# A change to a kernel

A Trainium2 kernel in raw Bass. Each change is traced through the code before it is run; then its result is given, and at the end why.

## The inputs

From the reference program:

~~~python
D_MODEL = 1024
BATCH = 1
SEQ = 256
DEPTH = 2
N_A_LAYERS = DEPTH // 2
N_B_LAYERS = DEPTH - N_A_LAYERS
N_DENSE_LAYERS = (DEPTH + 1) // 2
N_MOE_LAYERS = DEPTH // 2
A_HEADS = 8
A_HEAD_DIM = D_MODEL // A_HEADS
A_WIDTH = A_HEADS * A_HEAD_DIM
A_CHUNK = 32
B_HEADS = 16
B_KV_HEADS = 4
B_GROUP = B_HEADS // B_KV_HEADS
B_HEAD_DIM = D_MODEL // B_HEADS
CMP_BLOCK = 32
CMP_STRIDE = 16
CMP_HIDDEN = 256
SEL_BLOCK = 32
N_SELECT = 8
WINDOW = 512
Q_BLOCK = 64
N_BRANCH = 3
D_FF = 2816
N_EXPERTS = 8
TOP_K = 2
D_FF_EXPERT = 3584
NORM_EPS = 1e-6
SEL_BIG = 1e9
TINY = 1e-30
kernel_name = "yoco_hgrn2_nsa_moe_trunk"
_drawn_inputs = setup_inputs
def setup_inputs(seed: int = 0) -> dict:
    key = jax.random.key(seed)
    ks = jax.random.split(key, 25)
    dh = B_HEAD_DIM
    kv_cols = 6 * B_KV_HEADS * dh
    nsa_cols = B_HEADS * dh + N_BRANCH * B_HEADS
    return {
        "x": _normal(ks[0], (BATCH, SEQ, D_MODEL), 1.0),
        "norm_mix": 1.0 + _normal(ks[1], (DEPTH, D_MODEL), 0.02),
        "norm_ffn": 1.0 + _normal(ks[2], (DEPTH, D_MODEL), 0.02),
        "hgrn_w_in": _normal(ks[3], (N_A_LAYERS, D_MODEL, 4 * A_WIDTH), D_MODEL ** -0.5),
        "hgrn_w_out": _normal(ks[4], (N_A_LAYERS, A_WIDTH, D_MODEL), A_WIDTH ** -0.5),
        "hgrn_g_norm": 1.0 + _normal(ks[5], (N_A_LAYERS, A_HEAD_DIM), 0.02),
        "hgrn_lb_logits": _normal(ks[6], (N_A_LAYERS, A_WIDTH), 0.5),
        "kv_norm": 1.0 + _normal(ks[7], (D_MODEL,), 0.02),
        "kv_w": _normal(ks[8], (D_MODEL, kv_cols), D_MODEL ** -0.5),
        "cmp_pos_k": _normal(ks[9], (CMP_BLOCK, dh), 0.1),
        "cmp_w1_k": _normal(ks[10], (CMP_BLOCK * dh, CMP_HIDDEN), (CMP_BLOCK * dh) ** -0.5),
        "cmp_w2_k": _normal(ks[11], (CMP_HIDDEN, dh), CMP_HIDDEN ** -0.5),
        "cmp_pos_v": _normal(ks[12], (CMP_BLOCK, dh), 0.1),
        "cmp_w1_v": _normal(ks[13], (CMP_BLOCK * dh, CMP_HIDDEN), (CMP_BLOCK * dh) ** -0.5),
        "cmp_w2_v": _normal(ks[14], (CMP_HIDDEN, dh), CMP_HIDDEN ** -0.5),
        "k_norm": 1.0 + _normal(ks[15], (N_BRANCH, dh), 0.02),
        "nsa_w_in": _normal(ks[16], (N_B_LAYERS, D_MODEL, nsa_cols), D_MODEL ** -0.5),
        "nsa_w_out": _normal(ks[17], (N_B_LAYERS, B_HEADS * dh, D_MODEL), (B_HEADS * dh) ** -0.5),
        "nsa_q_norm": 1.0 + _normal(ks[18], (N_B_LAYERS, dh), 0.02),
        "ffn_w_gu": _normal(ks[19], (N_DENSE_LAYERS, D_MODEL, 2 * D_FF), D_MODEL ** -0.5),
        "ffn_w_down": _normal(ks[20], (N_DENSE_LAYERS, D_FF, D_MODEL), D_FF ** -0.5),
        "moe_router": _normal(ks[21], (N_MOE_LAYERS, D_MODEL, N_EXPERTS), D_MODEL ** -0.5),
        "moe_w_gu": _normal(ks[22], (N_MOE_LAYERS, N_EXPERTS, D_MODEL, 2 * D_FF_EXPERT), D_MODEL ** -0.5),
        "moe_w_down": _normal(ks[23], (N_MOE_LAYERS, N_EXPERTS, D_FF_EXPERT, D_MODEL), D_FF_EXPERT ** -0.5),
    }
def setup_inputs(seed=0):
    import zlib
    import numpy as np
    out = dict(_drawn_inputs(seed))
    spreads = {}
    factors = {'hgrn_g_norm': 3.165,
     'kv_norm': 5.166,
     'cmp_pos_k': 5.886,
     'k_norm': 4.073,
     'nsa_q_norm': 8.0,
     'cmp_pos_v': 7.895}
    for name, (base, spread) in spreads.items():
        noise = np.random.default_rng([zlib.crc32(name.encode()), seed]).standard_normal(out[name].shape)
        drawn = base * np.exp(spread * noise) if base else spread * noise
        out[name] = __import__('jax').numpy.asarray(drawn.astype(out[name].dtype))
    for name, factor in factors.items():
        out[name] = (out[name] * factor).astype(out[name].dtype)
    return out
~~~

## The kernel

This version passes the check below. Parts that the changes do not touch are left out, as marked.

~~~python
from contextlib import ExitStack
import concourse.bass as bass
import numpy as np
from concourse import mybir
F32 = mybir.dt.float32
F32R = mybir.dt.float32r
BF16 = mybir.dt.bfloat16
U8 = mybir.dt.uint8
I32 = mybir.dt.int32
ALU = mybir.AluOpType
ACT = mybir.ActivationFunctionType
AX = mybir.AxisListType
P = 128
T, D = 256, 1024
TB, KD = T // P, D // P
NH_A, DH_A = 8, 128
NH, NG, GRP, DH = 16, 4, 4, 64
DA = DH + 2
FF, FFE, NE = 2816, 3584, 8
CB, CS, NCMP, CH = 32, 16, 15, 256
EPS, TINY, NEG = 1e-6, 1e-30, -1e30
SLOTS = 7
ARENA = 16384
ITEM = 4096
N_HGRN_IN, N_HGRN_OUT, N_GU, N_DOWN, N_KV, N_CMP, N_Q, N_OUT = 8, 2, 11, 6, 3, 2, 2, 2
I_HOUT = N_HGRN_IN
I_GU = I_HOUT + N_HGRN_OUT
I_DOWN = I_GU + N_GU
I_KV = I_DOWN + N_DOWN
I_CMP = I_KV + N_KV
# ... lines 31 to 37 stand in the diff
N_PLACE = ((6, 0), (6, 2), (0, 0), (0, 2), (1, 0), (1, 2), (6, 0))
N_PLACE_FREE = (2, 2, 4, 4, 6, 6, 4)
KV_BANK = (4, 5, 6, 7, 0, 1)
KT_BANK = (6, 7, 0, 1)
Q_BANK = (0, 1, 6, 7)
QT_BANK = ((4, 5), (2, 3), (4, 5), (4, 5))
UNITS = 12
OUT_BANK = (0, 1, 4, 5)
DOWN_BANK = (6, 7, 2, 3)
GROUPS = (3, 2, 3, 3, 3, 2, 4, 2)
RANK = (0, 6, 2, 3, 4, 5, 1, 7)
LAST = NE - 1
BEFORE = tuple(sum(GROUPS[:p]) for p in range(NE + 1))
CAPS = tuple(32 * g for g in GROUPS)
BASE = tuple(32 * g for g in BEFORE[:NE])
MAIN = 32 * BEFORE[NE]
SPILL_G = 3
SPILL_Y = (6, 7, 0)
SPILL = T - min(CAPS)
SPILLS = NE * SPILL // (32 * SPILL_G)
ZEROS = (BASE[LAST], NE * SPILL)
WIDE = (384, 512)
COLS = (0, 4 * WIDE[0])
DEEP = (WIDE[0] // 32, WIDE[1] // 32)
PHASES = ((0, 0), (0, 1), (1, 0), (1, 1))
FIRST = (0, 8, 16, 24, 32, 38)
# ... lines 64 to 69 stand in the diff
C_KPOS = C_QPOS + TB * NH * 2
C_CMASK = C_KPOS + TB * 2
C_CPOS = C_CMASK + TB * 32
C_TIE = C_CPOS + 2
C_HALF = C_TIE + 64
C_EKEY = C_HALF + 8
C_TBL = C_EKEY + NE
C_ONE = C_TBL + 4 * NE
C_FOLD = C_ONE + 1
C_ALL = C_FOLD + NG * NCMP
LEVELS = [0, 1, 2, 4, 8, 16, 32, 64, 128]
MLEV = 8
G_MIX0, G_MIX1, G_FFN0, G_FFN1, G_KV, G_HG = 0, 8, 16, 24, 32, 40
R_GAIN = 41
G_ROWS = 48
GQ, GK = 0, 1
def constants():
    f = np.zeros((P, C_ALL), np.float32)
    p = np.arange(P)
    f[:, C_ID:C_ID + P] = np.eye(P)
    f[:, C_IOTA:C_IOTA + P] = p
    f[:, C_TRI:C_TRI + P] = p[:, None] < p[None, :]
    f[:, C_ONE] = 1.0
    f[:, C_FOLD:C_FOLD + NG * NCMP] = p[:, None] % DH == np.arange(NG * NCMP)[None, :]
    slope = np.array([2.0 ** (-8.0 * (h + 1) / NH) for h in range(NH)], np.float32)
    for tb in range(TB):
        t = (tb * P + p).astype(np.float32)
        for h in range(NH):
            f[:, C_QPOS + (tb * NH + h) * 2] = -slope[h] * t
            f[:, C_QPOS + (tb * NH + h) * 2 + 1] = slope[h]
        f[:, C_KPOS + tb * 2] = 1.0
        f[:, C_KPOS + tb * 2 + 1] = t
        for c in range(32):
            seen = (t >= c * CS + CB - 1) & (c < NCMP)
            f[:, C_CMASK + tb * 32 + c] = np.where(seen, 0.0, NEG)
    f[:, C_CPOS] = 1.0
    f[:, C_CPOS + 1] = (p % 32) * CS + CB - 1
    f[:, C_TIE:C_TIE + 64] = (np.arange(8)[None, :] < np.arange(8)[:, None]).reshape(1, 64)
    f[:, C_HALF:C_HALF + 8] = -0.5
    f[:, C_EKEY:C_EKEY + NE] = [1e6] + [NE - 1 - e for e in range(1, NE)]
    for q in range(NE):
        f[:, C_TBL + q] = BASE[q]
        f[:, C_TBL + NE + q] = CAPS[q]
        f[:, C_TBL + 3 * NE + q] = RANK[q]
        f[:, C_TBL + 2 * NE + q] = MAIN + SPILL * q - CAPS[q] - BASE[q]
    m = np.zeros((P, MLEV, P), np.float32)
    s, t = p[:, None], p[None, :]
    for n, lev in enumerate(LEVELS[:MLEV]):
        if lev == 0:
            m[:, n] = s == t
        else:
            m[:, n] = (s // (2 * lev) == t // (2 * lev)) & (s % (2 * lev) < lev) & (t % (2 * lev) >= lev)
    causal = np.where(s >= t, 0.0, NEG)
    return f, np.concatenate([m.reshape(P, MLEV * P), causal], 1).astype(np.float32)
class Steps:
    def __init__(self, eng, sem):
        self.eng, self.sem, self.n, self.loop = eng, sem, 0, None
    def __call__(self, ins):
        self.n += 1
        ins.then_inc(self.sem, 1)
        self.eng.wait_ge(self.sem, self.n if self.loop is None else self.loop + self.n)
def trunk(nc, x, norm_mix, norm_ffn, hgrn_w_in, hgrn_w_out, hgrn_g_norm, kv_norm, kv_w,
          cmp_pos_k, cmp_w1_k, cmp_w2_k, cmp_pos_v, cmp_w1_v, cmp_w2_v, k_norm,
          nsa_w_in, nsa_w_out, nsa_q_norm, ffn_w_gu, ffn_w_down, moe_router, moe_w_gu, moe_w_down,
          const_f32, const_masks, out):
    with ExitStack() as ctx:
        def sb(name, shape, dt=F32):
            return ctx.enter_context(nc.sbuf_tensor(name, shape, dt))
        def sem(name):
            return ctx.enter_context(nc.semaphore(name))
        at0 = -(-nc.sbuf_base // 32) * 32
        ring = sb("ring", [P, SLOTS, ITEM])
        h = sb("h", [P, TB, D])
        at_xs = -(-nc.sbuf_base // 32) * 32
        xs = sb("xs", [P, TB, D])
        at_xT = -(-nc.sbuf_base // 32) * 32
        xT = sb("xT", [P, KD, T])
        cf = sb("cf", [P, C_ALL])
        cu = sb("cu", [P, MLEV, P], U8)
        cb = sb("cb", [P, 4 * P + 1], BF16)
        sel_b = sb("sel_b", [P, (TB + 1) * NE], BF16)
        gain = sb("gain", [P, 56])
        gnar = sb("gnar", [P, 4])
        small = sb("small", [P, 512])
        at_arena = -(-nc.sbuf_base // 32) * 32
        arena = sb("arena", [P, ARENA])
        bank = ctx.enter_context(nc.psum_tensor("bank", [P, 8, 512], F32))
        class Area:
            def __init__(self, at=0):
                self.at = at
            def __call__(self, *dims):
                n = int(np.prod(dims))
                v = arena[:, self.at:self.at + n]
                self.at += n
                assert self.at <= ARENA, self.at
                if len(dims) == 1:
                    return v
                names = "abcd"[:len(dims)]
                kw = {names[i]: dims[i] for i in range(1, len(dims))}
                return v.rearrange(f"p ({' '.join(names)}) -> p {' '.join(names)}", **kw)
        def over(name, shape, at):
            return nc.alloc_sbuf_tensor_at(name, shape, F32R, offset=at)
# ... lines 172 to 184 stand in the diff
        def part_before(n):
            home, first, last = places[n]
            there = [m for m in range(max(0, n - 40), n) if places[m][0] == home and places[m][1] < last and first < places[m][2]]
            return max(there + [n - RAWS]) if there or n >= RAWS else None
        ring_lo = [over(f"ring_lo{n}", [P, ITEM], at0 + 4 * n * ITEM) for n in range(SLOTS)]
        f_xhi, f_xlo = over("f_xhi", [P, KD, T], at_xs), over("f_xlo", [P, KD, T], at_xT)
        f_hlo, f_hhi = over("f_hlo", [P, 2 * N_GU, T], at_arena), over("f_hhi", [P, 2 * N_GU, T], at_arena + 4 * (2 * N_GU * T + 2048))
        f_whi = [over(f"f_whi{n}", [P, QUART], at_arena + 4 * (ARENA - (n + 1) * QUART)) for n in range(F_PARTS)]
        assert 4 * N_GU * T + 2048 + F_PARTS * QUART <= ARENA
        n_arena = [over(f"n_arena{n}", [P, QUART], at_arena + 4 * at) for n, at in enumerate((5632, 6656, 9600, 10624))]
        n_xhi, n_xlo = over("n_xhi", [P, KD, T], at_arena), over("n_xlo", [P, KD, T], at_arena + 4 * 2048)
        q_xhi = ring_lo[6][:, 2 * QUART:4 * QUART].rearrange("p (k t) -> p k t", k=KD)
        q_xlo = ring_lo[0][:, 0:2 * QUART].rearrange("p (k t) -> p k t", k=KD)
        ident = cf[:, C_ID:C_ID + P]
        A = Area()
        a_q, a_k, a_c = A(NH_A, T), A(NH_A, T), A(NH_A, T)
        a_x, a_ql, a_kl = A(NH_A, T), A(NH_A, T), A(NH_A, T)
        a_st = A(2, TB, 4, P)
        a_v = A(TB, D)
        a_so = xT[:, 0:4, :].rearrange("p k t -> p (k t)").rearrange("p (g j t) -> p g j t", g=2, j=4)
        a_sg = ring[:, 5, 0:TB * D].rearrange("p (b n) -> p b n", b=TB)
        o_xhi, o_xlo = over("o_xhi", [P, KD, T], at_arena + 4 * 4 * 2048), over("o_xlo", [P, KD, T], at_arena)
        a_on = arena[:, 3 * 2048:4 * 2048].rearrange("p (b n) -> p b n", b=TB)
        a_sq = arena[:, 5 * 2048:6 * 2048].rearrange("p (b n) -> p b n", b=4)
        A = Area(2 * N_GU * T)
        f_sl = A(4, 256)
        f_hm = A(2, TB, 256)
        A = Area()
        b_xk = A(KD, T)
        b_qT = A(NH, T)
        b_kT = A(2, NG, T)
        b_v = A(2, TB, NG * DH)
        b_kc = A(P)
        b_vc = A(NG, DH)
        b_cS = arena[:, A.at:A.at + 4 * P].rearrange("p (j t) -> p j t", j=4)
        b_cin = A(TB * D)[:, 0:CB * NG * NCMP].rearrange("p (j g c) -> p j g c", g=NG, c=NCMP)
        b_gate = A(TB, 48)
        U = A.at
        b_aug = A(2, 8, DA)
        b_sq = A(512)
        b_cT = A(NG, T)
        b_raw = xs
        b_w2 = A(2, 2, DH)
        b_pos = A(P)
        b_posT = A(CB)
        b_hid = A(2, 2, P)
        b_hs = b_cT.rearrange("p g t -> p (g t)")[:, 0:2 * CH].rearrange("p (k c) -> p k c", k=2)
        b_kca = A(DA)
        b_wg = A(KD, 48)
        b_p = b_xk.rearrange("p k t -> p (k t)").rearrange("p (u n) -> p u n", u=2)
        A = Area(U + 2 * 8 * DA + 512)
        b_pT = A(2, 8, P)
        b_cp = A(NH, 32)
        b_cpT = A(4, P)
        A = Area()
        m_sel, m_cnt, m_lg, m_ranks, m_row = A(TB + 1, NE), A(TB, NE), A(TB, NE), A(TB + 1, NE), A(TB, NE)
        m_pos, m_all = m_ranks[:, 0:TB, :], m_ranks[:, TB, :]
        m_cmp, m_cmp2 = A(TB, NE, NE), A(TB, NE, NE)
        m_one, m_two, m_pick = A(2, TB, NE), A(2, TB, NE), A(2, TB)
        m_wt = A(2, TB)
        m_wr = A(KD, NE)
        m_P = A(TB, CAPS[0])
        m_key, m_at, m_Q, m_order = A(NE), A(NE), A(NE, NE), A(NE)
        m_tab3, m_tab = A(3, NE, NE), A(3, NE)
        m_spilt, m_jump, m_e = A(TB, NE), A(TB, NE), A(TB, NE)
        m_ov, m_in, m_good, m_last, m_mix, m_over, m_to = (A(2, TB) for _ in range(7))
        m_r7, m_w7 = A(TB), A(TB)
        m_PW = A(TB, 2, 4, 32)
        m_PT = A(2, T)
        m_x = A(4, 256)
        m_sl = A(4, 512)
        assert A.at <= 6144
        m_rT = arena[:, 6144:6144 + KD * T].rearrange("p (k t) -> p k t", k=KD)
        A = Area(8192)
        m_t = A(4, DEEP[0], 32), A(4, DEEP[1], 32)
        m_y = A(4, 256)
        A = Area(14848)
        m_h = A(2, 512)
# ... lines 263 to 268 stand in the diff
        m_exp = sb("m_exp", [P, NE], I32)
        b_zero = arena[:, U + 4096:U + 4096 + 512]
        x_rows = nc.dram_tensor("x_rows", [MAIN + NE * SPILL, D], F32, kind="Internal").ap()
        y_rows, z_rows = (nc.dram_tensor(name, [zero + 1, D], F32, kind="Internal").ap()
                          for name, zero in zip(("y_rows", "z_rows"), ZEROS))
        slot_full = [sem(f"slot_full{s}") for s in range(SLOTS)]
        q_used, q_hi, q_lo, f_x_ok, f_h_ok = (sem(n) for n in ("q_used", "q_hi", "q_lo", "f_x_ok", "f_h_ok"))
        x_in, const_in, gain_in, misc_in, wr_in = (sem(n) for n in ("x_in", "const_in", "gain_in", "misc_in", "wr_in"))
        gains_ps, gains_ok = sem("gains_ps"), sem("gains_ok")
        h_ready = sem("h_ready")
        ss_ready, rs_ready, xs_ready = sem("ss_ready"), sem("rs_ready"), sem("xs_ready")
        xT_ps, xT_dve, xT_act = sem("xT_ps"), sem("xT_dve"), sem("xT_act")
        proj_ready, f_logged, f_taken, key_ok, qv_taken = (
            sem(n) for n in ("proj_ready", "f_logged", "f_taken", "key_ok", "qv_taken"))
        dist_ready, fac_ready, ops_ready, pair_ps, pair_taken, zeroed = (
            sem(n) for n in ("dist_ready", "fac_ready", "ops_ready", "pair_ps", "pair_taken", "zeroed"))
        o_ps, osq_ready, oss_ready, ors_ready, on_ready, oT_ps, oT_act = (
            sem(n) for n in ("o_ps", "osq_ready", "oss_ready", "ors_ready", "on_ready", "oT_ps", "oT_act"))
        sg_ready, res_ps, oT_lo = sem("sg_ready"), sem("res_ps"), sem("oT_lo")
        v_hi, v_lo = sem("v_hi"), sem("v_lo")
        gu_ps, sl_ready, hm_ready, hT_ps, hT_ready = (
            sem(n) for n in ("gu_ps", "sl_ready", "hm_ready", "hT_ps", "hT_ready"))
        n3_ps, n3_dve, n3_act = (sem(n) for n in ("n3_ps", "n3_dve", "n3_act"))
        kv_ps, kv_sq, kv_ss, kv_rs, kv_norm_ok, kv_raw = (
            sem(n) for n in ("kv_ps", "kv_sq", "kv_ss", "kv_rs", "kv_norm_ok", "kv_raw"))
        kT_ps, kT_ready, cT_ps, cT_ready, cin_ready, hid_ps, hs_ready, hsT_ps, hid_ready, kvc_ps, kvc_ready = (
            sem(n) for n in ("kT_ps", "kT_ready", "cT_ps", "cT_ready", "cin_ready", "hid_ps", "hs_ready", "hsT_ps", "hid_ready", "kvc_ps", "kvc_ready"))
        kc_ss, kc_rs, kca_ready, kcT_ps, kcT_ready, pos_ps, pos_ready = (
            sem(n) for n in ("kc_ss", "kc_rs", "kca_ready", "kcT_ps", "kcT_ready", "pos_ps", "pos_ready"))
        gate_ps, gate_exp = sem("gate_ps"), sem("gate_exp")
        q_ps, q_sq, q_ss, q_rs, qa_ready, qT_ps, qT_ready = (
            sem(n) for n in ("q_ps", "q_sq", "q_ss", "q_rs", "qa_ready", "qT_ps", "qT_ready"))
        cs_ps, cs_shift, cs_exp, cs_taken, cp_ready, cpT_ps, cpT_ready = (
            sem(n) for n in ("cs_ps", "cs_shift", "cs_exp", "cs_taken", "cp_ready", "cpT_ps", "cpT_ready"))
        cs_out, csT_ps, heads_ps = sem("cs_out"), sem("csT_ps"), sem("heads_ps")
        s_ps, max_ready, p_ready, n_ready, pT_ps, pT_dve, pT_act, av_ps, heads_ok = (
            sem(n) for n in ("s_ps", "max_ready", "p_ready", "n_ready", "pT_ps", "pT_dve", "pT_act", "av_ps", "heads_ok"))
# ... lines 306 to 312 stand in the diff
        e_ps, e_sl, e_h, e_t, y_ps, y_ready, y_out = (
            sem(n) for n in ("e_ps", "e_sl", "e_h", "e_t", "y_ps", "y_ready", "y_out"))
        y_got = [sem(f"y_got{tb}") for tb in range(TB)]
        PT_ready, sc_taken = (
            sem(n) for n in ("PT_ready", "sc_taken"))
        out_done = sem("out_done")
        dve_step, act_step, pool_step = sem("dve_step"), sem("act_step"), sem("pool_step")
        init_ok, masks_ok, neg_ok = sem("init_ok"), sem("masks_ok"), sem("neg_ok")
        S_SS, S_MS, S_RS = 0, 8, 16
        S_O = 32
        S_K = 96
        S_Q = 160
        S_C = 272
        S_CM = 288
        S_A = 400
        S_L = 456
        S_NEG = 450
        block = ctx.enter_context(nc.Block())
        def unit(u):
            return (0, u, None) if u < NG else (1, (u - NG) // 2, (u - NG) % 2)
        def score_banks(u):
            return bank[:, 2 * (u % 2):2 * (u % 2) + 2, :]
        def score_rows(u):
            w = P if u < NG else T
            return score_banks(u).rearrange("p b (n t) -> p (b n) t", t=w), 1024 // w, w
        def heads_bank(g):
            return bank[:, 6 + g % 2, 0:256]
        def inverse(i, tb):
            at = S_SS + 3 * (2 * i + tb) + 2
            return small[:, at:at + 1]
        def slot(i):
            return ring[:, i % SLOTS, :]
        def halves(v, m):
            return v.rearrange("p n t -> p (n t)").rearrange("p (b w m) -> p b w m", w=2, m=m)
        def full(i):
            return 32 * (i // SLOTS + 1)
        def quarter_used(d):
            n, a = divmod(d, 4)
            if n < N_GU:
                return (gu_ps, 2 * n + 2) if a == 3 else (q_used, 3 * n + a + 1)
            return q_used, 3 * N_GU + d - 4 * N_GU + 1
        def quarter(d):
            s, a = (I_GU + d // 4) % SLOTS, slice(QUART * (d % 4), QUART * (d % 4) + QUART)
            return ring[:, s, a], ring_lo[s][:, a]
        def n_item(s):
            return I_KV + s // 4 if s < 4 * N_KV else I_Q + s // 4 - N_KV
        def n_quarter(s):
            i, a = n_item(s) % SLOTS, slice(QUART * (s % 4), QUART * (s % 4) + QUART)
            return ring[:, i, a], ring_lo[i][:, a]
        def n_high(s):
            if s < 6:
                return (n_arena[0:2] + f_whi[0:2] + n_arena[2:4])[s][:, :]
            i, a = N_PLACE[s // 2 - 3]
# ... lines 366 to 375 left out
        def v_quarter(s):
            i, a = (4 + s // 4) % SLOTS, slice(QUART * (s % 4), QUART * (s % 4) + QUART)
# ... lines 378 to 422 left out
        def ends_phase(s):
            return s + 1 in FIRST[1:5] or s + 1 == N_PART
        def part_used(n):
            p, s = divmod(n, N_PART)
            if s + 1 == N_PART:
# ... lines 428 to 430 left out
            return w_free, (N_PART - 5) * p + sum(not ends_phase(q) for q in range(s + 1))
        E_ALL, T_ALL, F_ALL, S_ALL = 4 * BEFORE[NE], 2 * BEFORE[NE], (N_PART - 5) * NE, BEFORE[NE]
        Y_SENT = 64 * LAST
        @block.sync
        def _(sp):
            sp.dma_start(h[:, 0, :], x[0, 0:P, :]).then_inc(x_in, 16)
            sp.dma_start(h[:, 1, :], x[0, P:T, :]).then_inc(x_in, 16)
            i = 0
            def load(parts):
                nonlocal i
                if i >= SLOTS:
                    sp.wait_ge(*left(i - SLOTS))
                for dst, src in parts:
                    sp.dma_start(dst, src).then_inc(slot_full[i % SLOTS], 16)
                i += 1
            def columns(w, c0):
                dst = slot(i).rearrange("p (k c) -> p k c", k=KD)
                src = w[:, c0:c0 + 512].rearrange("(k p) c -> p k c", p=P)
                return [(dst[:, 4 * a:4 * a + 4, :], src[:, 4 * a:4 * a + 4, :]) for a in range(2)]
            w = hgrn_w_in[0]
            for part in (1, 0, 2, 3):
                for c in range(2):
                    load(columns(w, part * D + c * 512))
            for c in range(2):
                load(columns(hgrn_w_out[0], c * 512))
            for n in range(N_GU):
                dst = slot(i).rearrange("p (k g c) -> p k g c", k=KD, g=2)
                load([(dst[:, :, g, :], ffn_w_gu[0, :, g * FF + n * 256:g * FF + (n + 1) * 256]
                       .rearrange("(k p) c -> p k c", p=P)) for g in range(2)])
            for n in range(N_DOWN):
                b = min(4, FF // P - 4 * n)
                dst = slot(i).rearrange("p (b c) -> p b c", b=4)
                src = ffn_w_down[0, 4 * n * P:(4 * n + b) * P, :].rearrange("(b p) c -> p b c", p=P)
                load([(dst[:, 0:b, 512 * a:512 * a + 512], src[:, :, 512 * a:512 * a + 512]) for a in range(2)])
            for c in range(N_KV):
                load(columns(kv_w, c * 512))
            for a in range(N_CMP):
                dst = slot(i).rearrange("p (j c) -> p j c", j=16)
                load([(dst[DH * kv:DH * kv + DH, :, :],
                       w1[a * 16 * DH:(a + 1) * 16 * DH, :].rearrange("(j d) c -> d j c", d=DH))
                      for kv, w1 in enumerate((cmp_w1_k, cmp_w1_v))])
            for c in range(N_Q):
                load(columns(nsa_w_in[0], c * 512))
            sp.wait_ge(zero_made, 1)
            for a in range(2):
                sp.dma_start(x_rows[0:MAIN, :].rearrange("(n p) c -> p n c", n=8)[:, :, 512 * a:512 * a + 512],
                             b_zero[0:MAIN // 8, :].unsqueeze(1).broadcast_to([MAIN // 8, 8, 512])).then_inc(rows_zero, 16)
            for rows, zero in zip((y_rows, z_rows), ZEROS):
                sp.dma_start(rows[zero:zero + 1, :].rearrange("p (a c) -> p a c", a=2),
                             b_zero[0:1, :].unsqueeze(1).broadcast_to([1, 2, 512])).then_inc(rows_zero, 16)
            for c in range(N_OUT):
                load(columns(nsa_w_out[0], c * 512))
            assert i == I_MOE
            def weights(dst, s, e):
                ph, n = phase_of(s)
                if ph < 4:
                    c, up = PHASES[ph]
                    c0 = up * FFE + COLS[c]
                    src = moe_w_gu[0, bass.ds(e, 1), :, c0:c0 + 4 * WIDE[c]].rearrange("o (p k) c -> p (o k) c", k=KD)
                    return sp.dma_start(dst[:, 0:4 * WIDE[c]], src[:, n, :])
                c = ph - 4
                src = moe_w_down[0, bass.ds(e, 1), COLS[c]:COLS[c] + P * DEEP[c], :].rearrange(
                    "o (p b) c -> p (o b) c", b=DEEP[c])
# ... lines 494 to 510 stand in the diff
                weights(ring_part(n), s, e).then_inc(part_full[n % RAWS], 16)
            sp.wait_ge(route_ready, 2)
            most = sp.value_load(flag[0:1, 0:1], min_val=0, max_val=T)
            with sp.If(most > 0):
                sp.wait_ge(y_ps, BEFORE[NE])
                for i in range(SPILLS):
                    p = i * NE // SPILLS
                    e = sp.value_load(m_exp[0:1, p:p + 1], min_val=0, max_val=NE - 1)
                    for s in range(N_PART):
                        ph, n = phase_of(s)
                        if n == 0 and 1 <= ph <= 4:
                            sp.wait_ge(e_ps, E_ALL + 4 * SPILL_G * i + SPILL_G * ph)
                        if n == 0 and ph == 5:
                            sp.wait_ge(w_free, F_ALL + i + 1)
                        if n == 0 and ph == 0 and i:
                            sp.wait_ge(y_ps, BEFORE[NE] + SPILL_G * i)
                        weights(spill_part(n), s, e).then_inc(spill_full, 16)
                sp.wait_ge(h_ready, 13)
            for j in range(4):
                tb, half = divmod(j, 2)
                sp.wait_ge(sc_taken, j + 1)
                sp.dma_start(out[0, P * tb:P * tb + P, 512 * half:512 * half + 512],
                             h[:, tb, 512 * half:512 * half + 512]).then_inc(out_done, 16)
            sp.wait_ge(out_done, 64)
        @block.gpsimd
        def _(pool):
            step = Steps(pool, pool_step)
            pool.dma_start(cf[:], const_f32).then_inc(const_in, 16)
            masks = arena[:, 2048:2048 + (MLEV + 1) * P]
            pool.wait_ge(const_in, 16)
            def inverse_rms(sums, n, width, got, count, told):
                pool.wait_ge(got, count)
                mean = small[:, sums + n:sums + 2 * n]
                step(pool.tensor_scalar(mean, small[:, sums:sums + n], 1.0 / width, EPS, ALU.mult, ALU.add))
                pool.tensor_tensor(small[:, sums + 2 * n:sums + 3 * n], mean,
                                   cf[:, C_HALF:C_HALF + n], ALU.pow).then_inc(told, 1)
            def norm(i):
                for tb in range(TB):
                    inverse_rms(S_SS + 3 * (2 * i + tb), 1, D, ss_ready, 2 * i + tb + 1, rs_ready)
            pool.dma_start(masks, const_masks).then_inc(const_in, 16)
            norm(0)
            pool.wait_ge(const_in, 32)
            pool.tensor_copy(cu[:].rearrange("p m t -> p (m t)"), masks[:, 0:MLEV * P]).then_inc(masks_ok, 1)
            pool.tensor_copy(cb[:, 0:P], cf[:, C_ID:C_ID + P]).then_inc(masks_ok, 1)
            pool.memset(cb[:, P:2 * P], 0.0).then_inc(masks_ok, 1)
            pool.tensor_copy(cb[:, 2 * P:3 * P], masks[:, MLEV * P:]).then_inc(masks_ok, 1)
            pool.tensor_copy(cb[:, 3 * P:4 * P], cf[:, C_TRI:C_TRI + P]).then_inc(masks_ok, 1)
            pool.tensor_copy(cb[:, 4 * P:4 * P + 1], cf[:, C_ONE:C_ONE + 1]).then_inc(masks_ok, 1)
            pool.memset(a_st, 0.0).then_inc(zeroed, 1)
            pool.memset(a_ql, 0.0)
            pool.memset(a_kl, 0.0).then_inc(zeroed, 1)
            for j in range(4):
                inverse_rms(S_O + 12 * j, 4, DH_A, oss_ready, j + 1, ors_ready)
# ... lines 564 to 592 left out
            def brought(first, block):
                for tb in range(TB):
                    for j in range(2):
                        n = first + TB * j + tb
# ... lines 597 to 614 left out
            with pool.If(most > 0):
# ... lines 616 to 623 left out
                for i in range(SPILLS):
                    at = slice(MAIN + 32 * SPILL_G * i, MAIN + 32 * SPILL_G * (i + 1))
                    pool.wait_ge(xt_ready, i + LAST)
                    bring(at, SPILL_G)
                    pool.wait_ge(y_ready, i * SPILL_G + (S_ALL + SPILL_G))
                    store(z_rows, slice(at.start - MAIN, at.stop - MAIN), SPILL_G)
# ... lines 630 to 632 left out
        def _(act):
            step = Steps(act, act_step)
            g = arena[:, 0:128]
            for k, (w, r) in enumerate(((norm_mix, G_MIX0), (norm_ffn, G_FFN0))):
                act.dma_start(g[r:r + 16, :], w.rearrange("l (k p) -> (l k) p", p=P)).then_inc(gain_in, 16)
            act.dma_start(g[G_KV:G_KV + 8, :], kv_norm.rearrange("(k p) -> k p", p=P)).then_inc(gain_in, 16)
            act.dma_start(g[G_HG:G_HG + 1, :], hgrn_g_norm).then_inc(gain_in, 16)
            act.dma_start(arena[GQ:GQ + 1, 128:128 + DH], nsa_q_norm).then_inc(gain_in, 16)
            act.dma_start(arena[GK:GK + 3, 128:128 + DH], k_norm).then_inc(gain_in, 16)
            def squared(i, tb, count, junk=None):
                if i == 0:
                    act.wait_ge(x_in, 32)
# ... lines 645 to 660 left out
            def weight_high(*ss):
                for s in ss:
                    i = 4 + s // 4
                    act.wait_ge(slot_full[i % SLOTS], full(i))
# ... lines 665 to 686 left out
            def out_high(s):
                i = I_HOUT + s // 4
                act.wait_ge(slot_full[i % SLOTS], full(i))
# ... lines 690 to 743 left out
            def round_to(n):
                for d in range(quarters[0], min(n, N_QUART)):
                    act.wait_ge(slot_full[(I_GU + d // 4) % SLOTS], full(I_GU + d // 4))
# ... lines 747 to 783 left out
            def weight_high(*ss):
                for s in ss:
                    i = n_item(s)
                    act.wait_ge(slot_full[i % SLOTS], full(i))
# ... lines 788 to 890 left out
            def heads_copied(tb, g):
                act.wait_ge(heads_ps, NG * tb + g + 1)
                act.activation(xT[:, 2 * g:2 * g + 2, P * tb:P * tb + P],
                               heads_bank(g).rearrange("p (k t) -> p k t", k=2), ACT.Copy).then_inc(heads_ok, 1)
# ... lines 895 to 939 left out
            for p in range(NE):
                G = GROUPS[p]
# ... lines 942 to 963 left out
        def _(dve):
# ... lines 965 to 978 left out
            dve.wait_ge(gain_in, 96)
            dve.memset(arena[0:4, 128 + DH:128 + DA], 1.0).then_inc(gains_ps, 1)
# ... lines 981 to 1022 left out
            for n in range(1, 9):
                m = LEVELS[n]
                for grp in range(2):
# ... lines 1026 to 1028 left out
                    end = c_[:, :, 0, m - 1:m].broadcast_to([P, nb, m])
                    if m > 1:
                        dve.tensor_tensor(x_[:, :, 0, :], end, c_[:, :, 0, :], ALU.subtract).then_inc(dist_ready, 1)
                for grp in range(2):
# ... lines 1033 to 1035 left out
                    end = c_[:, :, 0, m - 1:m].broadcast_to([P, nb, m])
# ... lines 1037 to 1041 left out
                    if n < 8:
                        step(dve.tensor_tensor(c_[:, :, 1, :], c_[:, :, 1, :], end, ALU.add))
# ... lines 1044 to 1088 left out
            def residual(first, j):
                tb, half = divmod(j, 2)
                dve.wait_ge(res_ps, first + j + 1)
                dst = h[:, tb, 512 * half:512 * half + 512]
                made = bank[:, DOWN_BANK[j] if first else j, :]
# ... lines 1094 to 1468 left out
            for n, kept, first in ((1, m_good, 0), (2, m_ov, MAIN)):
                zero = float(ZEROS[n - 1])
                step(dve.scalar_tensor_tensor(m_to, m_pick, -(zero + first), kept, ALU.add, ALU.mult))
# ... lines 1472 to 1511 left out
            for p in range(NE):
                G = GROUPS[p]
                for c in range(2):
                    for g in range(G):
                        n = products(p, 2 * c + 1) + g
                        at = 2 * BEFORE[p] + c * G + g
                        hidden(g, at % 2, bank_of(p, 2 * c + 1, g), c, n + 1, at + 1, at - 1 if at >= 2 else None,
# ... lines 1519 to 1538 left out
            with dve.If(most > 0):
                before = step.n
                with dve.Fori(0, SPILLS) as i:
# ... lines 1542 to 1544 left out
                    for c in range(2):
                        for g in range(SPILL_G):
                            at = T_ALL + c * SPILL_G + g
                            hidden(g, at % 2, SPILL_G + g, c,
                                   i * (4 * SPILL_G) + (E_ALL + (2 * c + 1) * SPILL_G + g + 1),
                                   i * (2 * SPILL_G) + (at + 1), i * (2 * SPILL_G) + (at - 1),
# ... lines 1551 to 1558 left out
        def _(pe):
# ... lines 1560 to 1573 left out
            def arrived(i):
                pe.wait_ge(slot_full[i % SLOTS], full(i))
            def cols(i):
                return slot(i).rearrange("p (k c) -> p k c", k=KD)
            pe.wait_ge(gain_in, 96)
            pe.wait_ge(gains_ps, 1)
            tp(bank[:, 4, 0:R_GAIN], arena[0:R_GAIN, 0:P], ident[0:R_GAIN, 0:R_GAIN])
            tp(bank[0:DA, 4, 64:68], arena[0:4, 128:128 + DA], ident[0:4, 0:4]).then_inc(gains_ps, 1)
# ... lines 1582 to 1596 left out
            def pairs(n, grp):
# ... lines 1598 to 1604 left out
                for tb in range(TB):
                    for hh in range(4):
                        hd = 4 * grp + hh
                        b = 4 + 2 * grp + tb
                        if n == MLEV:
# ... lines 1610 to 1612 left out
                            continue
# ... lines 1614 to 1717 left out
            def down_quarter(f):
                wh, wl = parts(4 * N_GU + f, D)
                order = [(kind, tb, c) for kind in range(3) for tb in range(TB) for c in range(2)]
                if f == 2 * N_GU - 1:
                    order.sort(key=lambda at: at[1])
# ... lines 1723 to 1901 left out
            def attend(u):
                tb, g, br = unit(u)
                copied(u)
                if br != 1 and NG * tb + g >= 2:
                    pe.wait_ge(heads_ok, NG * tb + g - 1)
# ... lines 1907 to 1967 left out
            for u in range(1, UNITS):
# ... lines 1969 to 1978 left out
                if u == 10:
                    pe.wait_ge(p_ready, 11)
                    pe.wait_ge(heads_ok, 4)
# ... lines 1982 to 2014 left out
                    pe.wait_ge(cs_taken, 2)
                if u == 6:
                    pe.wait_ge(cpT_ready, 2)
                turn(u)
            out_half(0, range(4, 8))
            attend(UNITS - 1)
            compressed_attend(1, NG - 1)
            out_half(1)
            pe.wait_ge(heads_ok, 8)
            out_half(2)
            pe.wait_ge(h_ready, 10)
            turn_rows(0, 2, 0, 4)
            turn_rows(0, 3, 4, 4)
            out_half(3, range(0, 4))
            pe.wait_ge(h_ready, 11)
            turn_rows(1, 0, 0, 4)
            out_half(3, range(4, 8))
            pe.wait_ge(wr_in, 80)
            pe.wait_ge(n3_dve, 1)
            pe.wait_ge(n3_act, 1)
            router(0, 0, 4)
            pe.wait_ge(h_ready, 12)
            turn_rows(1, 1, 4, 2)
            turn_rows(1, 2, 6, 2)
            router(0, 4, 4)
            pe.wait_ge(n3_act, 2)
            router(1, 0, 4)
            pe.wait_ge(n3_dve, 2)
            router(1, 4, 2)
            pe.wait_ge(n3_dve, 3)
            router(1, 6, 2)
            pe.wait_ge(sel_ready, 1)
            tri, ones = cb[:, 3 * P:4 * P], cb[:, 4 * P:4 * P + 1].broadcast_to([P, P])
            mm(bank[:, 5, 0:24], tri, sel_b[:, :], start=True, stop=False)
            mm(bank[:, 5, 8:24], ones, sel_b[:, 0:NE].unsqueeze(1).broadcast_to([P, 2, NE]), start=False, stop=False)
            mm(bank[:, 5, 16:24], ones, sel_b[:, NE:2 * NE], start=False, stop=True).then_inc(rank_ps, 1)
            pe.wait_ge(xs_ready, 4)
            pe.wait_ge(sel_ready, 2)
            for g in range(GROUPS[0]):
                for tb in range(TB):
                    for q in range(4):
                        last = mm(bank[32 * q:32 * q + 32, 7 - g, 0:256], m_P[:, tb, 32 * g:32 * g + 32],
                                  xs[:, tb, 256 * q:256 * q + 256], start=tb == 0, stop=tb == 1)
                last.then_inc(pick_ps, 1)
            def block_product(b, g, k, w, c, x):
                for j in range(4):
                    last = mm(bank[32 * j:32 * j + 32, b, 0:WIDE[c]], m_xt[:, x, g, k, :],
                              w[:, WIDE[c] * j:WIDE[c] * j + WIDE[c]], start=k == 0, stop=k == KD - 1)
                return last
            def row_product(y, g, b, w, c):
                for j in range(4):
                    last = mm(bank[32 * j:32 * j + 32, y, 0:256], m_t[c][:, g, b, :], w[:, b % 2, 256 * j:256 * j + 256],
                              start=c == 0 and b == 0, stop=c == 1 and b == DEEP[1] - 1)
# ... lines 2068 to 2075 stand in the diff
                for k in range(KD):
                    w = arrived_part(N_PART * p + FIRST[ph] + k)
                    for g in range(GROUPS[p]):
                        if k == 0 and turns.index((p, ph, g)) >= 8:
                            pe.wait_ge(*bank_free(p, ph, g))
                        if p == 0 and ph == 0 and k == 0:
                            pe.wait_ge(rows_ready, g + 1)
                        last = block_product(bank_of(p, ph, g), g, k, w, c, p % 2)
                        if k == KD - 1:
                            last.then_inc(e_ps, 1)
                    if k < KD - 1:
                        last.then_inc(w_free, 1)
            def down(p, c):
                G, parts = GROUPS[p], DEEP[c] // 2
                for i in range(parts):
                    w = arrived_part(N_PART * p + FIRST[4 + c] + i).rearrange("p (b c) -> p b c", c=D)
                    for b in (2 * i, 2 * i + 1):
                        for g in range(G):
                            if b == 0 and c == 0:
                                pe.wait_ge(*bank_free(p, 4, g))
                            if b == 0:
                                pe.wait_ge(e_t, 2 * BEFORE[p] + c * G + g + 1)
                            last = row_product(bank_of(p, 4, g), g, b, w, c)
                            if c and b == DEEP[1] - 1:
                                last.then_inc(y_ps, 1)
                    if not (c and i == parts - 1):
                        last.then_inc(w_free, 1)
            for p in range(NE):
                if p:
                    pe.wait_ge(xt_ready, p)
                wide(p, 0)
                if p == LAST:
                    pe.wait_ge(sel_ready, 3)
                    pe.wait_ge(*bank_free(LAST, "P turned", 0))
                    for g in range(2):
                        for tb in range(TB):
                            last = tp(bank[:, bank_of(LAST, "P turned", 0), T * g + P * tb:T * g + P * tb + P],
                                      m_PW[:, tb, g, :, :].rearrange("p j t -> p (j t)"), ident)
                    last.then_inc(pick_ps, 1)
                wide(p, 1)
                wide(p, 2)
                wide(p, 3)
                down(p, 0)
                down(p, 1)
            pe.wait_ge(e_h, T_ALL)
            pe.wait_ge(y_ready, S_ALL)
            for tb in range(TB):
                for g in range(2):
                    for j in range(4):
                        rows = slice(32 * j, 32 * j + 32)
                        last = mm(bank[:, 4 * tb + j, 0:256], m_PT[rows, g, P * tb:P * tb + P], m_y[rows, g, :],
                                  start=g == 0, stop=g == 1)
                last.then_inc(pick_ps, 1)
            pe.wait_ge(route_ready, 2)
            most = pe.value_load(flag[0:1, 0:1], min_val=0, max_val=T)
            with pe.If(most > 0):
                pe.wait_ge(sc_taken, 4)
                with pe.Fori(0, SPILLS) as i:
                    pe.wait_ge(xt_ready, i + (LAST + 1))
                    pe.wait_ge(y_ready, i * SPILL_G + S_ALL)
                    for ph, (c, up) in enumerate(PHASES):
                        pe.wait_ge(spill_full, i * (16 * N_PART) + 16 * FIRST[ph + 1])
# ... lines 2138 to 2146 left out
                    for c in range(2):
                        pe.wait_ge(spill_full, i * (16 * N_PART) + 16 * (FIRST[5] if c == 0 else N_PART))
# ... lines 2149 to 2160 left out
def kernel(**inputs):
# ... lines 2162 to 2169 left out
    for name, a in arrays.items():
        args.append(nc.dram_tensor(name, a.shape, mybir.dt.from_np(a.dtype), kind="ExternalInput").ap())
    args.append(nc.dram_tensor("out_h", (1, T, D), F32, kind="ExternalOutput").ap())
# ... lines 2173 to 2175 left out
~~~

## The check

Each version is built for the chip and then run in the instruction-level simulator with its race detector on. The run must end, and the outputs must be finite and agree with the reference within bounds. A version can fail by a data race, a semaphore race, a deadlock, NaN or inf, wrong values, a read of memory that it has not written, or a refusal by the build. The simulator fills memory that was never written with NaN and refuses most reads of bytes that still belong to an earlier tile.

## Change 1, to the kernel above

~~~diff
--- before.py
+++ after.py
@@ -31,7 +31,7 @@
 I_Q = I_CMP + N_CMP
 I_OUT = I_Q + N_Q
 I_MOE = I_OUT + N_OUT
-HALF, RAWS, CHUNK = ITEM // 2, 20, 512
+HALF, RAWS, CHUNK = ITEM // 2, 22, 512
 QUART, F_PARTS = ITEM // 4, 3
 N_QUART = 4 * N_GU + FF // P
 N_VG = 17
@@ -64,6 +64,8 @@
 N_PART = 46
 SIZES = tuple(4 * WIDE[0] // CHUNK if q < 16 else 4 for q in range(N_PART))
 LENGTHS = (SLOTS * ITEM // CHUNK - 8, 8, 4, 4)
+EARLY = {13: (8192, 3), 14: (14848, 3), 16: (9728, 4)}
+SENT_FIRST = (*range(13), 13, 14, 16, 21, 15, 17, 18, 19, 20)
 assert 4 * sum(WIDE) == FFE and SPILL % (32 * SPILL_G) == 0
 C_ID, C_IOTA, C_TRI = 0, 128, 256
 C_QPOS = 384
@@ -172,13 +174,19 @@
         def spill_part(r):
             return ring[:, 1 + r // 2, HALF * (r % 2):HALF * (r % 2) + HALF]
         homes = [ring[:, 1:SLOTS, :].rearrange("p s n -> p (s n)"), ring[:, 0, :], arena[:, 6144:8192], arena[:, 12800:14848]]
-        places = []
+        places, home, end = [], 0, 0
         for n in range(NE * N_PART):
             size = SIZES[n % N_PART]
-            home, at = (places[-1][0], places[-1][2]) if places else (0, 0)
-            while at + size > LENGTHS[home]:
-                home, at = (home + 1) % len(LENGTHS), 0
-            places.append((home, at, at + size))
+            if n in EARLY:
+                first, chunks = EARLY[n]
+                assert size == chunks
+                places.append((len(homes), 0, size))
+                homes.append(arena[:, first:first + CHUNK * size])
+                continue
+            while end + size > LENGTHS[home]:
+                home, end = (home + 1) % len(LENGTHS), 0
+            places.append((home, end, end + size))
+            end += size
         def ring_part(n):
             home, first, last = places[n]
             return homes[home][:, CHUNK * first:CHUNK * last]
@@ -263,6 +271,7 @@
         m_xt = xT[:].rearrange("p k t -> p (k t)").rearrange("p (w g b t) -> p w g b t", w=2, g=4, b=8)
         m_got = ((m_xt[:, 0, :, :, :].rearrange("p g b t -> p (g b t)"), m_x.rearrange("p g c -> p (g c)")),
                  (m_sl[:, 2:4, :].rearrange("p g c -> p (g c)"), m_t[1][:, 2:4, :, :].rearrange("p g b t -> p (g b t)")))
+        assert sorted(SENT_FIRST) == list(range(RAWS)) and places[20][0] == 2 and places[21][0] == 3
         assert LAST % 2 and GROUPS[LAST] == 2 and DEEP[1] == 16
         flag = sb("flag", [P, 1], I32)
         m_idx = sb("m_idx", [P, 6 * TB], I32)
@@ -306,7 +315,8 @@
         lg_ps, lg_shift, lg_exp, sel_ready, rank_ps, route_ready = (
             sem(n) for n in ("lg_ps", "lg_shift", "lg_exp", "sel_ready", "rank_ps", "route_ready"))
         SIGNALS = {0: 1, 1: 2, 2: 3, 3: 4, 4: 5, 13: 6, 16: 0}
-        part_full = [slot_full[SIGNALS[r]] if r in SIGNALS else sem(f"part_full{r}") for r in range(RAWS)]
+        part_full = [slot_full[SIGNALS[r]] if r in SIGNALS else sem(f"part_full{r}") for r in range(RAWS - 2)] + [x_in, gain_in]
+        landed_before = [2 * len(range(SIGNALS[r], I_MOE, SLOTS)) if r in SIGNALS else 0 for r in range(RAWS - 2)] + [2, 6]
         w_free, spill_full = sem("w_free"), sem("spill_full")
         zero_made, rows_zero, idx_ready, x_put, x_full, pick_ps, rows_ready, xt_ready = (
             sem(n) for n in ("zero_made", "rows_zero", "idx_ready", "x_put", "x_full", "pick_ps", "rows_ready", "xt_ready"))
@@ -494,17 +504,19 @@
                 return sp.dma_start(dst.rearrange("p (b c) -> p b c", c=D), src[:, 2 * n:2 * n + 2, :])
             sp.wait_ge(q_ps, 4)
             e = 0
-            for n in range(NE * N_PART):
+            for n in (*SENT_FIRST, *range(len(SENT_FIRST), NE * N_PART)):
                 p, s = divmod(n, N_PART)
                 if s == 0 and p:
                     if p == 1:
                         sp.wait_ge(route_ready, 1)
                     e = sp.value_load(m_exp[0:1, p:p + 1], min_val=0, max_val=NE - 1)
                 if n == 13:
+                    sp.wait_ge(heads_ok, 8)
+                if n == 15:
                     sp.wait_ge(res_ps, 11)
-                if n == 16:
+                if n == 18:
                     sp.wait_ge(res_ps, 12)
-                if n == 18:
+                if n == 20:
                     sp.wait_ge(lg_ps, 2)
                 if part_before(n) is not None:
                     sp.wait_ge(*part_used(part_before(n)))
@@ -2068,8 +2080,7 @@
                 return last
             def arrived_part(n):
                 r = n % RAWS
-                slots_before = 2 * len(range(SIGNALS[r], I_MOE, SLOTS)) if r in SIGNALS else 0
-                pe.wait_ge(part_full[r], 16 * (slots_before + n // RAWS + 1))
+                pe.wait_ge(part_full[r], 16 * (landed_before[r] + n // RAWS + 1))
                 return ring_part(n)
             def wide(p, ph):
                 c, up = PHASES[ph]
~~~

### Trace

**Step 1. The hunks in order.**
- `RAWS` goes from 20 to 22, so there are more parts in flight and more completion semaphores.
- `EARLY` and `SENT_FIRST` are new: an arena home for parts 13, 14 and 16, and an issue order for parts 0..21.
- The `places` loop now keeps a running `home, end`. Early parts get their own home.
- An assert is added on `SENT_FIRST` and on the homes of parts 20 and 21.
- `part_full` ends in `x_in` and `gain_in`, and `landed_before` is new.
- The SP loop uses the new order. Its waits are `heads_ok` 8 at part 13, `res_ps` 11 at 15, `res_ps` 12 at 18 and `lg_ps` 2 at 20.
- `arrived_part` uses `landed_before[r]`.

**Step 2. Placement by hand.** `SIZES` is 3 for q < 16 and 4 after. `LENGTHS` is (48, 8, 4, 4).
- Parts 0..12 take home 0, chunks 0..39.
- Part 13 goes to arena 8192..9728, and part 14 to 14848..16384.
- Part 15 takes home 0, 39..42. Part 16 goes to arena 9728..11776. Part 17 takes home 0, 42..46.
- Part 18 needs 46+4 > 48, so it moves to home 1, 0..4. Part 19 takes home 1, 4..8.
- Part 20 is in home 2, part 21 in home 3, and part 22 back in home 0, 0..4.

The asserted sizes (3, 3, 4) and homes hold. `len(LENGTHS)` stays 4, so the modulo does not pick up the appended homes. The build asserts close.

**Step 3. Slot reuse.** Part 15 covers the last chunk of slot 5 and two chunks of slot 6, and part 17 lies in slot 6. `I_OUT` is 34, so `nsa_w_out` column half 0 sits in slot 34 % 7 = 6 and half 1 in slot 0. `res_ps` 9..12 are the four output halves, with `tb, half = divmod(j, 2)`. Half 0 is last used at 11 and half 1 at 12. Part 15 waits for 11, and part 18, the first in slot 0, waits for 12. Part 20 overwrites `m_rT` (6144..8192) after `lg_ps` 2. These agree with the old rule.

**Step 4. Can the experts' own buffers collide with the early parts?** `m_t[0]` is 8192..9728, `m_t[1]` is 9728..11776, `m_y` ends at 12800, and `m_h` is 14848..15872. The c = 0 hidden product waits for phase 1's `e_ps`, issued at part 15. The PE completes matmuls in program order, so parts 13 and 14 have been read by then. `m_t[1]` is filled after phase 3, and part 16 is the first of phase 2. `m_got` touches `m_t[1][:, 2:4]` for the late gathers. No collision is visible.

**Step 5. What was in those arena bytes before?** Summing the attention area:
- `b_v` is 8192..9216, then `b_kc` and `b_vc` to 9600, and `b_cin` to 11648.
- `b_gate` runs to 11744 = U, and `b_aug` to 12800.
- `b_sq` runs to 13312, `b_pT` is 13312..15360, `b_cp` runs to 15872, and `b_cpT` to 16384.

`heads_ok` 8 follows `heads_ps` 8, after the last attention products. That covers PE reads of `b_v`, `b_vc`, `b_pT` and `b_cpT`, and their producers. Part 21 in 12800..14848 now comes before `lg_ps` 2. Whether the third norm's `junk` lies there is in lines left out.

**Step 6. Part 14 and `b_zero`.** `b_zero` is 15840..16352 and is the source of the SP zeroing DMAs, which signal `rows_zero`. SP prints no wait for `rows_zero` before part 14. Two DMAs of one issuer are not ordered by the queue (the Trainium skill, "DMA: Bandwidth & Descriptors"). However, `b_cpT` (15872..16384) overlaps the same bytes. If it is written after the zeroing, its writer must already wait for those reads, and `heads_ok` 8 inherits that. The line is left out, so this stays a small risk.

**Step 7. Counts of the new semaphores.** `x_in` gets two DMAs, 32, so the base is 2. `gain_in` gets 2 + 1 + 1 + 1 + 1 = 6 DMAs, 96, so the base is 6. Part 20 gives `x_in` 48 = 16*(2+0+1), and part 21 gives `gain_in` 112 = 16*(6+0+1). The printed waits for 32 and 96 stand at the start of ACT, DVE and PE, long before `heads_ok` 8. These counts close.

**Step 8. The ring at 22.** Part 22 waits for `part_before` = 1, the max of overlaps {0, 1} and 22-22 = 0. A middle part such as 100 includes 78 in its list, so one signal never has two parts outstanding. The last part, 367, includes 345 in the same way. PE frees in part order, so sending 16 and 21 before 15 does not form a cycle. PE reaches `res_ps` 11 and 12 without any expert part. No deadlock.

**Step 9. The reused `slot_full` signals.** `SIGNALS` still maps 13 to `slot_full[6]` and 16 to `slot_full[0]`, while both now leave after `heads_ok` 8.
- For 13, item 34 ends slot 6's count at `full(34)` = 160. PE needs item 34 for `out_half(0, range(4, 8))`, which precedes `attend(UNITS - 1)` and so precedes `heads_ps` 8. That is ordered.
- For 16, item 35 ends slot 0's count at `full(35)` = 192. Its first consumer is `out_half(1)`, printed after `compressed_attend(1, NG - 1)`, which produces the last `heads_ps`. ACT then raises `heads_ok` to 8 independently of PE's next wait.

**Step 10. Following slot 0.** Before the change, part 16 waited for `res_ps` 12, which lies past PE's wait for item 35. Now SP may issue parts 13, 14 and 16 as soon as `heads_ok` is 8. Suppose item 35's first DMA has brought 176 and the second is outstanding. Part 16's increments can then lift `slot_full[0]` to 192 and pass PE's wait with half of the slot's weights missing. The DMA page of the Trainium skill names this hazard for two DMAs in flight sharing one semaphore. SP prints no wait for item 35's completion, and `part_before(16)` is `None`. An `arrived(I_OUT + 1)` in left-out PE lines before the last attention would close it.

**Step 11. Weighing.** Placement, counts and arena lifetimes hold as far as printed. The weak place is `slot_full[0]`: part 16's increment moved ahead of the point that ordered it after the wait for 192. If that wait stands where the weights are first used, the detector should report a semaphore race. Lesser risks are the hidden `junk` and `rows_zero` lines, either of which would be a data race. The forecast leans to the semaphore race, with real doubt because `out_half` is not printed.

Verdict before the run: it fails with a semaphore race (chance of passing: 42 in 100).

### Result

The version failed with a semaphore race.

~~~text
SemaphoreRace: SP (I-199) increments semaphore 100:slot_full0 from 192 to 208 and is not ordered after PE (I-11989)'s wait for it >= 192, which can be met by SP (I-180) (incremented it to 176), SP (I-181) (incremented it to 192) and also by SP (I-181) (incremented it to 192) and this update: on hardware the wait may pass after either.
~~~

## Trying a fix

Step 10 found it: part 16's update takes `slot_full0` from 192 to 208, while PE's wait for 192 counts SP's 176 and 192. The repair here is to order that update after both increments. An SP wait for 192 before part 16 does this without restoring `res_ps` 12.

~~~diff
--- before.py
+++ after.py
@@ -513,4 +513,6 @@
                 if n == 13:
                     sp.wait_ge(heads_ok, 8)
+                if n == 16:
+                    sp.wait_ge(slot_full[(I_OUT + 1) % SLOTS], full(I_OUT + 1))
                 if n == 15:
                     sp.wait_ge(res_ps, 11)
~~~

`full(35)` is 32 * 6 = 192 and 35 % 7 is slot 0, so SP issues part 16 only after every increment that PE's wait counts. Both DMAs are already issued, so the added wait cannot close a cycle. Part 13 is ordered through `heads_ps` 8. The remaining risk is a data race: part 21 now precedes `lg_ps` 2, and part 14 covers `b_zero`, with their unprinted neighbours unknown. That leaves moderate doubt, but passing is more likely. Chance of passing: 77 in 100.

The patched version passed the check.

The run confirms that the added wait removes the semaphore race, and that no data race in the simulator lay behind it; the patched version was not run on a chip. The patch cures the fault: part 16 is issued once item 35 has landed. SP now holds part 16, and every part sent after it, until then. Giving part 16 a completion semaphore of its own is another place to mend.

## Why change 1 failed

For a wait for at least a count, a later increment is safe when it is ordered after the wait, or after the increments that the wait counted. In the old order `res_ps` 12 gave part 16 the first of these, since PE reaches it only after using item 35. `heads_ok` 8 gives neither. The DMA page of the Trainium skill gives the same hazard for two DMAs in flight on one semaphore, so a chip could read unlanded weights.

The trace in hindsight. The forecast of the trace was right. Steps 9 and 10 decided it and hold: item 35's target, part 16 released by `heads_ok` 8, and no printed wait between them. Step 10 left open whether PE's wait stands in left-out lines before the last attention, and the result shows that it is not ordered before SP's increment.

Steps 5 and 6 left the norm's `junk` and the `rows_zero` order open. The patched version keeps those placements and adds no wait for either, so the simulator found no race there. It also keeps `13: 6`, in line with step 9. No second fault showed.

To carry over. When a DMA that shares a completion semaphore with earlier loads is issued sooner, check that its new gate comes after the consumer's wait for the earlier count, or after the increments that this wait counts. A gate that only proves the destination free proves neither.
